# A change to a kernel

A Trainium2 kernel in raw Bass. Each change is traced through the code before it is run; then its result is given, and at the end why.

## The inputs

From the reference program:

~~~python
D_MODEL = 1024
BATCH = 1
SEQ = 512
DEPTH = 2
DEC_BATCH = 8
DEC_SEQ = 4
PAST_LEN = 2048
PAGE_SIZE = 128
N_EVEN = (DEPTH + 1) // 2
N_ODD = DEPTH // 2
D_SCONV = D_MODEL // 2
SCONV_W = 3
RET_HEADS = 4
RET_DK = (D_MODEL // 2) // RET_HEADS
RET_DV = RET_DK
RET_CHUNK = 128
ROPE_BASE = 10000.0
NSA_HEADS = 16
NSA_KV = 4
NSA_GROUP = NSA_HEADS // NSA_KV
NSA_DH = D_MODEL // NSA_HEADS
CMP_LEN = 32
CMP_STRIDE = 16
CMP_HIDDEN = 2 * NSA_DH
SLC_BLOCK = 64
SLC_TOPN = 16
WINDOW = 512
Q_BLOCK = 128
D_FF = 256 * ((8 * D_MODEL // 3 + 255) // 256)
FFN_W = 3
ALPHA = (2.0 * DEPTH) ** 0.25
BETA = (8.0 * DEPTH) ** -0.25
LN_EPS = 1e-5
NEG_INF = -1e30
FORCE_BONUS = 1e4
EVEN_SPLITS = [D_SCONV, D_SCONV, D_SCONV, RET_HEADS * RET_DK, RET_HEADS * RET_DK, RET_HEADS * RET_DV, RET_HEADS * RET_DV]
D_IN_EVEN = sum(EVEN_SPLITS)
D_MIX_EVEN = D_SCONV + RET_HEADS * RET_DV
ODD_SPLITS = [NSA_HEADS * NSA_DH] + [NSA_KV * NSA_DH] * 6 + [3 * NSA_HEADS]
~~~

The reference program's inputs, by name, type and shape:

~~~text
x_prompt: float32 [1, 512, 1024]
x_sample: float32 [8, 4, 1024]
state_sconv: float32 [1, 8, 2, 512]
state_ret: float32 [1, 8, 4, 128, 128]
cache_cmp_k: float32 [1, 160, 128, 4, 64]
cache_cmp_v: float32 [1, 160, 128, 4, 64]
cache_slc_k: float32 [1, 160, 128, 4, 64]
cache_slc_v: float32 [1, 160, 128, 4, 64]
cache_win_k: float32 [1, 8, 512, 4, 64]
cache_win_v: float32 [1, 8, 512, 4, 64]
state_ffn_conv: float32 [2, 8, 2, 2816]
page_table: int32 [8, 16]
w_in_even: float32 [1, 1024, 3584]
sconv_w: float32 [1, 3, 512]
sconv_b: float32 [1, 512]
ret_gn_g: float32 [1, 512]
w_out_even: float32 [1, 1024, 1024]
w_in_odd: float32 [1, 1024, 2608]
cmp_pe: float32 [1, 2, 32, 64]
cmp_w1: float32 [1, 2, 2048, 128]
cmp_w2: float32 [1, 2, 128, 64]
w_out_odd: float32 [1, 1024, 1024]
ln_mix_g: float32 [2, 1024]
ln_mix_b: float32 [2, 1024]
ffn_w_up: float32 [2, 1024, 5632]
ffn_conv_w: float32 [2, 3, 2816]
ffn_conv_b: float32 [2, 2816]
ffn_w_down: float32 [2, 2816, 1024]
ln_ffn_g: float32 [2, 1024]
ln_ffn_b: float32 [2, 1024]
~~~

## The kernel

This version passes the check below. Parts that the changes do not touch are left out, as marked.

~~~python
from contextlib import ExitStack
import numpy as np
import concourse.bass as bass
from concourse import mybir
F32 = mybir.dt.float32
F32R = mybir.dt.float32r
I32 = mybir.dt.int32
ALU = mybir.AluOpType
ACT = mybir.ActivationFunctionType
AX = mybir.AxisListType
MAP = 53080
D = 1024
SEQ, NB, NT = 512, 8, 4
NS = NB * NT
T = SEQ + NS
HT = T // 2
KC = D // 128
# ... lines 18 to 30 left out
ALPHA = 4.0 ** 0.25
# ... lines 32 to 37 left out
PB, SB = {}, {}
_p = _s = 0
for _n, _a, _b in GEMMS:
    PB[_n], SB[_n] = _p, _s // 2
# ... lines 42 to 45 left out
        self.sem, self.n = sem, len(names)
# ... lines 47 to 49 left out
def layout_consts():
# ... lines 51 to 63 left out
    scale = 128 ** -0.5
# ... lines 65 to 76 left out
    row = np.arange(128)
# ... lines 78 to 94 left out
    c["earlier"] = np.tile((j[None, :] < j[:, None]).astype(float).reshape(1, -1), (128, 1))
# ... lines 96 to 107 left out
def build(nc, A):
    ctx = ExitStack()
    with ctx:
        def sem(name):
            return ctx.enter_context(nc.semaphore(name))
        ptab = ctx.enter_context(nc.sbuf_tensor("ptab", [1, NB * NPG], I32))
        ps = ctx.enter_context(nc.psum_tensor("ps", [128, 8, 512], F32))
        map_at = (nc.sbuf_base + 31) // 32 * 32
        WG = KC * 48
        BIG_AT = 2 * KC * T
# ... lines 118 to 123 left out
        F = [place("big", BIG_AT, RING_AT, F32), place("ring", RING_AT, SLOTS_AT, F32), place("slots", SLOTS_AT, GATES_AT, F32),
# ... lines 125 to 136 left out
        def as_f32(v):
            return v.bitcast(F32)
        def by_chunk(v, k):
            return v.rearrange("p (k t) -> p k t", k=k)
        xhs, xls = (by_chunk(span(R, k * KC * T, KC * T), KC) for k in range(2))
        big, bigs = (by_chunk(span(v, BIG_AT, 28 * T), 28) for v in (F, R))
# ... lines 143 to 156 left out
        K = {}
# ... lines 158 to 168 left out
        eps = alloc(1)
# ... lines 170 to 195 left out
        def ln_row(r, k):
            return big[:, (20, 24, 16, 24)[r] + k, :]
# ... lines 198 to 200 left out
        pieces = sem("pieces")
        freed = [sem(f"freed{s}") for s in range(2)]
# ... lines 203 to 205 left out
        x0_hi, x0_lo = sem("x0_hi"), sem("x0_lo")
        mix_hi, mix_lo = sem("mix_hi"), sem("mix_lo")
        att_hi, att_lo = sem("att_hi"), sem("att_lo")
        wg_hi, wg_lo = sem("wg_hi"), sem("wg_lo")
        hid_hi, hid_lo = sem("hid_hi"), sem("hid_lo")
        ln_hi = sem("ln_hi")
        w1_in = sem("w1_in")
# ... lines 213 to 219 stand in the diff
        def half(v):
            return v.rearrange("p (h t) -> p h t", h=2)
# ... lines 222 to 251 stand in the diff
        RD = Steps(sem("rope_dve"), ["sin", "cos", "add"])
        RP = Steps(sem("ret_pe"), ["kT", "vT", "sc", "o", "kv"])
        RV = Steps(sem("ret_dve"), ["kn", "st", "qd", "state"])
        RA = Steps(sem("ret_act"), ["vn", "o"])
        SP_ = Steps(sem("rets_pe"), ["kT", "vT", "sc", "o"])
        SV = Steps(sem("rets_dve"), ["kn", "st", "qd", "vb"])
        SA = Steps(sem("rets_act"), ["vn", "o"])
# ... lines 259 to 278 left out
        ATT_H, ATT_L = 8, 20
# ... lines 280 to 327 left out
        NA = Steps(sem("prep_act"), ["sig", "V0", "V2", "C", "Bk", "hk", "Bv", "hv"])
# ... lines 329 to 332 left out
        class Units:
            def __init__(self, names):
                self.sem = {k: sem(f"unit_{k}") for k in names.split()}
            def done(self, eng, name, R, u):
                eng.wait_ge(self.sem[name], R * 8 + (u + 1 + LEAD.get(name, 0)))
        UN = Units("s t o e ta dm cm mx my rc fa p tb")
# ... lines 339 to 367 left out
        def feed_in1(eng, part, take):
            def body(i, scale, last=False):
                for q in range(4):
                    if not (last and q >= 2):
                        part(PB["in1"] + i * 4 + (q + 2), (q + 2) % 4, PB["in1"] // 4 + i + ((q + 2) // 4 + 1), 1024)
                    take(i, q, scale)
# ... lines 374 to 386 left out
        def NSA_PE(pe, product):
# ... lines 388 to 418 left out
            for v in range(2):
# ... lines 420 to 424 left out
                for part in range(2):
                    bank = (6, 0)[v] + part
# ... lines 427 to 612 left out
                        if t == 15:
                            mm.then_inc(XP.sem, 1)
                pe.wait_ge(XD.sem, XD.at("pv", r))
                for g in range(2):
                    mm = pe.transpose(ps[:, 7, 256 + g * 128:384 + g * 128], sc_w[:, g * 128:(g + 1) * 128], K["ident"])
                mm.then_inc(XP.sem, 1)
            pair(0)
# ... lines 620 to 626 stand in the diff
            act.activation(gate_t.rearrange("p (h t) -> p h t", h=2), ps[0:48, 4:6, 0:HT], ACT.Sigmoid).then_inc(NA.sem, 1)
            for t in (0, 2):
                act.wait_ge(NP.sem, NP.at(f"V{t}"))
                act.activation(v_nat_p[:, :, t, :], ps[:, t, :].rearrange("p (v n) -> p v n", v=2), ACT.Copy).then_inc(NA.sem, 1)
            act.wait_ge(freed[1], SB["out1"])
            for g in range(4):
                for par in range(2):
                    src = big[64 * (g % 2):64 * (g % 2) + 64, KVR + 2 + g // 2, 0:SEQ].rearrange("p (n c r) -> p r c n", c=8, r=2)
                    op = act.activation(c_p[64 * par:64 * par + 64, 1, :, g, :], src[:, par, :, :], ACT.Copy)
            op.then_inc(NA.sem, 1)
            for v in range(2):
                act.wait_ge(NP.sem, NP.at(("k1", "v1")[v]))
                act.wait_ge(ND.sem, ND.at(f"cb{v}"))
                act.activation(bs_p, ps[:, (7, 1)[v], 0:128].rearrange("p (g n) -> p g n", g=4), ACT.Identity,
                               bias=cbias[:, v:v + 1]).then_inc(NA.sem, 1)
                act.wait_ge(ND.sem, ND.at(("prek", "prev")[v]))
                act.activation(hid_p[:, :, 0:31], hid_p[:, :, 0:31], ACT.Gelu_apprx_tanh).then_inc(NA.sem, 1)
            def q_copy(row, gp):
                act.activation(q_st[gp].unsqueeze(1), big[:, bass.ds(row, 1), 0:SEQ], ACT.Copy).then_inc(q_in, 1)
            def e(R, u):
# ... lines 647 to 651 left out
                for k in range(2):
                    act.activation(prob[:, g2, 512 * k:512 * k + n], ps[:, 2 * g2 + k, 0:n], ACT.Exp,
                                   bias=nmax[:, g2, k + 1:k + 2], accum_out=rsum[:, g2, k + 1:k + 2])
                act.activation(prob_c[:, u % 4, 0:31], prob_c[:, u % 4, 0:31], ACT.Exp,
                               bias=nmax[:, g2, 0:1], accum_out=rsum[:, g2, 0:1]).then_inc(UN.sem["e"], 1)
            def ta(R, u):
# ... lines 658 to 660 left out
                act.activation(pt_b[u % 2][:, 0:8, :].rearrange("p (k t) n -> p k (t n)", k=2)[:, :, 0:n], ps[:, 5:7, 0:n],
                               ACT.Copy).then_inc(UN.sem["ta"], 1)
            def round_(i, gp, last):
# ... lines 664 to 666 left out
                elif not last:
                    q_copy(i + 1, 0)
                for u in U:
                    if not last or u < 7:
# ... lines 671 to 674 left out
                act.activation(big[:, bass.ds(i + 4 * gp, 1), 0:SEQ], ps[:, 7, :].unsqueeze(1), ACT.Copy).then_inc(out_free, 1)
# ... lines 676 to 685 left out
            def pair(r):
                def first(c):
# ... lines 688 to 691 left out
                    act.activation(bs_s[b], ps[:, 2 * b + 1, :], ACT.Identity, bias=cbias[:, c // 2:c // 2 + 1]).then_inc(XA.sem, 1)
# ... lines 693 to 698 left out
                act.activation(pc[:, 0:NCMP], ps[:, 6, 0:NCMP], ACT.Exp, bias=s_nm[:, 0:1], accum_out=s_sum[:, 0:1]).then_inc(XA.sem, 1)
                first(2)
                act.wait_ge(XD.sem, XD.at("smx", r))
                act.activation(sc_s, sc_s, ACT.Exp, bias=s_nm[:, 1:2], accum_out=s_sum[:, 1:2]).then_inc(XA.sem, 1)
                act.wait_ge(XD.sem, XD.at("wmx", r))
                act.activation(sc_w, sc_w, ACT.Exp, bias=s_nm[:, 2:3], accum_out=s_sum[:, 2:3]).then_inc(XA.sem, 1)
                first(3)
                act.wait_ge(XP.sem, XP.at("tc", r))
                act.activation(pt_c[0:NCMP, :], ps[0:NCMP, 6, 256:384], ACT.Copy).then_inc(XA.sem, 1)
                act.wait_ge(XP.sem, XP.at("tw", r))
                act.activation(pt4(4), ps[:, 5, :], ACT.Copy)
                act.activation(pt_fw[0:32, :], ps[0:32, 4, 128:256], ACT.Copy).then_inc(XA.sem, 1)
# ... lines 711 to 876 left out
                ve.wait_ge(XP.sem, XP.at("po", r))
# ... lines 878 to 891 left out
        def NSA_POOL(po, stores, hist_store):
# ... lines 893 to 909 left out
            def pair(r):
# ... lines 911 to 922 left out
                for b in range(2):
                    po.dma_start(win_k[:, b, :, :], A["win_k"][bass.ds(r * 2 + b, 1), :, :, :].rearrange("a p g n -> (a p) g n")).then_inc(win_in, 16)
                    for q in range(2):
                        po.dma_start(big[:, 12 + 2 * b + q, 0:512].rearrange("p (t n) -> p t n", t=2),
                                     A["win_v"][bass.ds(r * 2 + b, 1), 2 * q:2 * q + 2, :, :].rearrange("a t p n -> p (a t) n")).then_inc(win_in, 16)
# ... lines 928 to 945 left out
            with po.Fori(1, 4) as r:
# ... lines 947 to 952 left out
        def _(sp):
            def piece(n, s, src, size):
                if not (isinstance(n, int) and n < 4):
                    sp.wait_ge(w_lo, n - 3)
                sp.dma_start(raw[s][:, 0:size], src).then_inc(w_in[s], 16)
            def stream(name, first=False):
                w = A["w_" + name]
                count = dict((g[0], g[1]) for g in GEMMS)[name]
                if name.startswith("down"):
                    with sp.Fori(0, 2) as i:
                        for q in range(12):
                            m, part = q // 3, q % 3
                            size = (8, 8, 6)[part] * 128
                            piece(PB[name] + i * 12 + q, q % 4,
                                  w[bass.ds(i * 4 + m, 1), :, part * 1024:part * 1024 + size].rearrange("m p n -> (m p) n"), size)
                    return
                start = 0
                if first:
                    for s in range(4):
                        piece(s, s, w[s], 1024)
                        if s == 0:
                            for k in range(0, KC, 2):
                                sp.dma_start(big[:, 20 + k:22 + k, :], A["xT"][:, k:k + 2, :]).then_inc(x_in[k // 2], 16)
                    start = 1
                if name == "out1":
                    piece(PB[name], 0, w[0], 1024)
                    sp.wait_ge(XD.sem, XD.at("ov", 3))
                    for s in range(1, 4):
                        piece(PB[name] + s, s, w[s], 1024)
                    start = 1
                with sp.Fori(start, count // 4) as i:
                    for s in range(4):
                        piece(PB[name] + i * 4 + s, s, w[bass.ds(i * 4 + s, 1), :, :].rearrange("m p n -> (m p) n"), 1024)
            stream("in0", True)
            for name in ("out0", "up0", "down0"):
                stream(name)
# ... lines 989 to 994 stand in the diff
                for k in range(ks):
                    if ready:
                        ready(k)
                    for w_part, v_part in ((0, 0), (0, 1), (1, 0)):
                        for h in range(2):
                            mm = pe.matmul(ps[:, 2 * psum_set + h, 0:HT], split[:, slot % 2, w_part, k * 128:(k + 1) * 128],
                                           rhs(k)[v_part][:, h * HT:(h + 1) * HT],
# ... lines 1002 to 1012 stand in the diff
                            pe.wait_ge(hid_lo, FC * layer + (8, 16, FC)[part])
                            if part == 0:
# ... lines 1015 to 1020 stand in the diff
                        pe.wait_ge(w_lo, PB[name] + i * 4 + (s + 1))
                        if not (peeled and name == "in0") or s >= 2:
                            pe.wait_ge(freed[s % 2], SB[name] + i * 2 + s // 2)
# ... lines 1024 to 1029 stand in the diff
                with pe.Fori(1 if ready else 0, rolled) as i:
# ... lines 1031 to 1047 stand in the diff
                return lambda k: pe.wait_ge(ln_x, 8 * r + k + 1)
            def rope_gap(n):
                if n >= 2:
                    pe.wait_ge(RD.sem, RD.at("sin", n - 2))
                for h in range(2):
                    mm = pe.matmul(ps[:, 4 + 2 * (n % 2) + h, 0:HT], K["swap"], big[:, n, h * HT:(h + 1) * HT],
                                   start=True, stop=True)
# ... lines 1055 to 1116 left out
            def retention_gap(g):
                if g == 0:
                    pe.wait_ge(early_in, 16)
                    pe.wait_ge(freed[0], 4)
                    pe.wait_ge(freed[1], 4)
# ... lines 1122 to 1124 left out
                elif g < 12:
                    if g == 4:
                        pe.wait_ge(consts_in, 32)
                        pe.wait_ge(RD.sem, RD.at("add", 7))
                        pe.wait_ge(freed[0], 6)
                        pe.wait_ge(freed[1], 6)
# ... lines 1131 to 1138 left out
            product("in0", x_parts, lambda k: pe.wait_ge(x0_lo, k + 1), retention_gap)
# ... lines 1140 to 1148 left out
            pe.wait_ge(freed[0], 14)
            pe.wait_ge(freed[1], 14)
            for h in range(RH):
                if h:
                    pe.wait_ge(GN["cen"], h)
                for u in range(2):
                    mm = pe.matmul(ps[:, 4 + u, 0:HT], K["mean_h"], big[:, QZ + h, u * HT:(u + 1) * HT], start=True, stop=True)
                mm.then_inc(GN["mean"], 1)
                state_product(h)
                at = 6 if h % 2 == 0 else 2
                pe.wait_ge(GN["sq"], h + 1)
                if h >= 2:
                    pe.wait_ge(GN["std"], h - 1)
                for u in range(2):
                    mm = pe.matmul(ps[:, at + u, 0:HT], K["mean_h"], gn_sq[h % 2][:, u * HT:(u + 1) * HT], start=True, stop=True)
# ... lines 1164 to 1179 stand in the diff
                act.wait_ge(w_in[s], 16 * turn)
                if not (isinstance(n, int) and (n < 2 or n in (PB["out1"], PB["out1"] + 1))):
                    act.wait_ge(pieces, n - 1)
                act.activation(split[:, s % 2, 0, 0:size], raw[s][:, 0:size], ACT.Copy).then_inc(w_hi, 1)
            def take_even(name, i, s, scale=1.0):
                act.wait_ge(pieces, PB[name] + i * 4 + (s + 1))
                act.activation(half2(big[:, bass.ds(i * 4 + s, 1), :]), pset(0), ACT.Copy, scale=scale).then_inc(freed[0], 1)
            def half2(v):
                return v.rearrange("p a (h t) -> p (a h) t", h=2)
            hi(0, 0, 1)
            for k in range(KC):
                act.wait_ge(x_in[k // 2], 16)
                act.activation(xhs[:, k, :], big[:, 20 + k, :], ACT.Copy).then_inc(x0_hi, 1)
            hi(1, 1, 1)
# ... lines 1194 to 1200 left out
            def retention_gap(g):
                if 4 <= g < 12 and g % 2 == 0:
# ... lines 1203 to 1206 left out
                    act.activation(v_nat[:, :], ps[:, 5, :], ACT.Copy).then_inc(RA.sem, 1)
                elif 4 <= g < 12:
                    c = (g - 4) // 2
                    act.wait_ge(RP.sem, RP.at("o", c))
                    act.activation(big[:, QZ:QZ + 4, c * 128:c * 128 + 128], ps[:, 7, :].rearrange("p (h n) -> p h n", h=4),
                                   ACT.Copy).then_inc(RA.sem, 1)
                elif g == 12:
                    act.wait_ge(SP_.sem, SP_.at("vT"))
                    act.wait_ge(RP.sem, RP.at("kv", 3))
                    act.activation(v_nat[0:32, :], ps[0:32, 5, :], ACT.Copy).then_inc(SA.sem, 1)
                elif g == 13:
                    act.wait_ge(SP_.sem, SP_.at("o"))
                    act.activation(big[:, QZ:QZ + 4, SEQ:T], ps[:, 7, 0:128].rearrange("p (h n) -> p h n", h=4),
                                   ACT.Copy).then_inc(SA.sem, 1)
            feed(act, hi, "in0", lambda i, q: take_even("in0", i, q) if q % 2 == 0 else None, gap=retention_gap)
            act.wait_ge(nsa_in, 32)
            act.activation(wg_h.rearrange("p k n -> p (k n)"), wg, ACT.Copy).then_inc(wg_hi, 1)
            act.wait_ge(freed[1], 14)
# ... lines 1225 to 1227 left out
            act.activation(bigs[:, MIX_H:MIX_H + 4, :], big[:, HZ:HZ + 4, :], ACT.Copy).then_inc(mix_hi, 1)
            act.wait_ge(pool_set, 1)
            def head_hi(h):
                act.wait_ge(GN["mul"], h + 1)
                act.activation(bigs[:, MIX_H + 4 + h, :], big[:, QZ + h, :], ACT.Copy).then_inc(mix_hi, 1)
            def gn_square(h):
# ... lines 1234 to 1236 left out
                act.activation(gn_sq[h % 2], big[:, QZ + h, :], ACT.Square).then_inc(GN["sq"], 1)
            def gn_std(h):
# ... lines 1239 to 1242 left out
                act.activation(half(gn_sd[h % 2]), ps[:, at:at + 2, 0:HT], ACT.Sqrt, bias=eps[:, 0:1]).then_inc(GN["std"], 1)
            gn_square(0)
            gn_square(1)
            gn_std(0)
            gn_std(1)
            for h in range(2, RH):
                gn_square(h)
                head_hi(h - 2)
# ... lines 1251 to 1269 stand in the diff
                def row(jb, u, peeled):
                    j = jb * 2 + u
                    hi(PB[name] + jb * 4 + (2 * u + 2), (2 * u + 2) % 4, PB[name] // 4 + jb + (1 + (u + 1) // 2))
                    if not peeled:
                        act.wait_ge(fd.sem, fd.at("c2", j + base - 2))
                        act.wait_ge(fp.sem, fp.at("out", j + base - 2))
                    act.activation(ffn_a[:, u, 2:2 + HT], ps[:, 0, 0:HT], ACT.Copy)
                    act.activation(ffn_a[:, u, 2 + HT:SO], ps[:, 1, 0:SEQ - HT], ACT.Copy)
                    act.activation(ffn_a[:, u, SO:CW].rearrange("p (b w) -> p b w", b=NB)[:, :, 2:6],
                                   ps[:, 1, SEQ - HT:HT].rearrange("p (b w) -> p b w", b=NB), ACT.Copy).then_inc(freed[0], 1)
                def gelu(jb, u, peeled):
                    j = jb * 2 + u
                    act.wait_ge(fd.sem, fd.at("c2", j + base))
                    if not peeled:
                        act.wait_ge(freed[1], SB[name] + j - 1)
# ... lines 1285 to 1288 left out
                    hi(PB[name] + jb * 4 + (2 * u + 3), (2 * u + 3) % 4, PB[name] // 4 + jb + (1 + (u + 1) // 2))
                    act.wait_ge(freed[1], SB[name] + j + 1)
                    act.activation(bigs[:, bass.ds(j, 1), :], big[:, 22 + u:23 + u, :], ACT.Copy).then_inc(hid_hi, 1)
                row(0, 0, True)
                gelu(0, 0, True)
                row(0, 1, True)
                gelu(0, 1, True)
                with act.Fori(1, FC // 2) as jb:
                    row(jb, 0, False)
# ... lines 1298 to 1317 stand in the diff
                ve.wait_ge(w_hi, n + 1)
                ve.tensor_tensor(split[:, s % 2, 1, 0:size], raw[s][:, 0:size], as_f32(split[:, s % 2, 0, 0:size]),
                                 ALU.subtract).then_inc(w_lo, 1)
            def take_odd(name, i, s, scale=None):
                ve.wait_ge(pieces, PB[name] + i * 4 + (s + 1))
                dst = big[:, bass.ds(i * 4 + s, 1), :].rearrange("p a (h t) -> p (a h) t", h=2)
                if scale is None:
                    ve.tensor_copy(dst, pset(1)).then_inc(freed[1], 1)
                else:
                    ve.tensor_scalar(dst, pset(1), scale, None, ALU.mult).then_inc(freed[1], 1)
            lo(0, 0, 1)
            for k in range(KC):
                ve.wait_ge(x0_hi, k + 1)
                ve.tensor_tensor(xls[:, k, :], big[:, 20 + k, :], as_f32(xhs[:, k, :]), ALU.subtract).then_inc(x0_lo, 1)
            lo(1, 1, 1)
# ... lines 1333 to 1336 left out
            def rope_gap(n):
                ve.wait_ge(rope_pe, n + 1)
                if n:
                    ve.wait_ge(RD.sem, RD.at("add", n - 1))
                ve.tensor_tensor(half(rope_t), ps[:, 4 + 2 * (n % 2):6 + 2 * (n % 2), 0:HT], half(K["rope_sin"]),
                                 ALU.mult).then_inc(RD.sem, 1)
                ve.tensor_tensor(big[:, n, :], big[:, n, :], K["rope_cos"], ALU.mult).then_inc(RD.sem, 1)
                ve.wait_ge(RD.sem, RD.at("cos", n))
                ve.tensor_tensor(big[:, n, :], big[:, n, :], rope_t, ALU.add).then_inc(RD.sem, 1)
            def scores_gap(c):
# ... lines 1347 to 1350 left out
                ve.tensor_tensor(by_head(k_nat), by_head(ps[:, 4, :]),
                                 K["kdec"].unsqueeze(2).to_broadcast([128, RH, 128]), ALU.mult).then_inc(RV.sem, 1)
                ve.wait_ge(RP.sem, RP.at("sc", c))
                ve.tensor_tensor(s_dec, ps[:, 6, :], K["decay"], ALU.mult).then_inc(RV.sem, 1)
                ve.tensor_tensor(by_head(q_dec), big[:, QZ:QZ + 4, tok], by_head(K["qdec"]), ALU.mult).then_inc(RV.sem, 1)
            def state_gap(c):
# ... lines 1357 to 1361 left out
                for h in range(RH):
                    hs = slice(h * 128, h * 128 + 128)
                    op = ve.scalar_tensor_tensor(out=state[:, hs], in0=state[:, hs], scalar=float(gam[h]),
                                                 in1=ps[:, 4, hs], op0=ALU.mult, op1=ALU.add)
                op.then_inc(RV.sem, 1)
            def sample_scores_gap():
                ve.wait_ge(SP_.sem, SP_.at("kT"))
                ve.tensor_tensor(k_nat[0:32, :].rearrange("p (h n) -> p h n", h=RH), ps[0:32, 4, :].rearrange("p (h n) -> p h n", h=RH),
                                 K["kdec_s"][0:32, :].unsqueeze(2).to_broadcast([32, RH, 128]), ALU.mult).then_inc(SV.sem, 1)
                ve.wait_ge(SP_.sem, SP_.at("sc"))
                ve.tensor_tensor(s_dec[0:32, 0:128], ps[0:32, 6, 0:128], K["decay_s"][0:32, :], ALU.mult).then_inc(SV.sem, 1)
                ve.tensor_tensor(q_dec[:, 0:128].rearrange("p (h n) -> p h n", h=RH), big[:, QZ:QZ + 4, SEQ:T],
                                 K["qdec_s"].rearrange("p (h n) -> p h n", h=RH), ALU.mult).then_inc(SV.sem, 1)
            def retention_gap(g):
                if g == 0:
                    ve.wait_ge(early_in, 16)
                    ve.wait_ge(freed[0], 4)
                    ve.wait_ge(freed[1], 4)
# ... lines 1380 to 1382 left out
                elif g < 12:
                    if g == 4:
                        ve.wait_ge(RD.sem, RD.at("add", 7))
# ... lines 1386 to 1392 left out
            def spread_values(h):
                if h:
                    ve.wait_ge(kv_s, 2 * h)
                ve.tensor_tensor(v_blk[0:32, :].rearrange("p (b e) -> p b e", b=NB),
                                 v_nat[0:32, h * 128:(h + 1) * 128].unsqueeze(1).to_broadcast([32, NB, 128]),
                                 K["seq_of"][0:32, :].unsqueeze(2).to_broadcast([32, NB, 128]), ALU.mult).then_inc(SV.sem, 1)
            def new_states(h):
                for u in range(2):
# ... lines 1401 to 1403 left out
                    ve.scalar_tensor_tensor(out=st, in0=st, scalar=float(gam4[h]),
                                            in1=ps[:, (2 * h + u) % 2, :].rearrange("p (b e) -> p b e", b=4),
                                            op0=ALU.mult, op1=ALU.add).then_inc(st_s, 1)
# ... lines 1407 to 1409 left out
            ve.tensor_tensor(bigs[:, MIX_L[0]:MIX_L[3] + 1, :], big[:, HZ:HZ + 4, :], as_f32(bigs[:, MIX_H:MIX_H + 4, :]),
                             ALU.subtract).then_inc(mix_lo, 1)
            ve.wait_ge(wg_hi, 1)
            ve.tensor_tensor(wg_l.rearrange("p k n -> p (k n)"), wg, as_f32(wg_h.rearrange("p k n -> p (k n)")), ALU.subtract).then_inc(wg_lo, 1)
            def head_lo(h):
                ve.wait_ge(mix_hi, 2 + h)
                ve.tensor_tensor(bigs[:, MIX_L[4 + h], :], big[:, QZ + h, :], as_f32(bigs[:, MIX_H + 4 + h, :]),
                                 ALU.subtract).then_inc(mix_lo, 1)
            def gn_center(h):
                o = big[:, QZ + h, :]
                ve.wait_ge(GN["mean"], h + 1)
                ve.tensor_tensor(half(o), half(o), ps[:, 4:6, 0:HT], ALU.subtract).then_inc(GN["cen"], 1)
# ... lines 1422 to 1426 left out
            for h in range(RH):
# ... lines 1428 to 1432 left out
                ve.scalar_tensor_tensor(out=o, in0=o, scalar=K["gn_g"][:, h:h + 1], in1=sd, op0=ALU.mult,
                                        op1=ALU.mult).then_inc(GN["nrm"], 1)
                ve.wait_ge(GN["nrm"], h + 1)
                ve.wait_ge(gn_gate, 1)
                ve.tensor_tensor(o, o, big[:, GZ + h, :], ALU.mult).then_inc(GN["mul"], 1)
                if h:
                    head_lo(h - 1)
                if h + 1 < RH:
                    new_states(h + 1)
                if h + 2 < RH:
# ... lines 1443 to 1477 stand in the diff
                cw = K["fconv"].rearrange("p (l c w) -> p l c w", l=2, c=FC)[:, layer, :, :]
                def row(jb, u, peeled):
                    j = jb * 2 + u
                    a, c = ffn_a[:, u, :], ffn_c[:, u, 0:CO]
                    w = cw[:, bass.ds(j, 1), :].rearrange("p a w -> p (a w)")
                    lo(PB[name] + jb * 4 + (2 * u + 2), (2 * u + 2) % 4, None)
                    ve.wait_ge(freed[0], SB[name] + j + 1)
                    ve.wait_ge(fp.sem, fp.at("in", j + base))
                    if not peeled:
                        ve.wait_ge(fa.sem, j + base - 1)
                    ve.tensor_scalar(c, a[:, 0:CO], w[:, 0:1], w[:, 3:4], ALU.mult, ALU.add).then_inc(fd.sem, 1)
                    for q in (1, 2):
                        ve.wait_ge(fd.sem, fd.at(f"c{q - 1}", j + base))
                        ve.scalar_tensor_tensor(out=c, in0=a[:, q:q + CO], scalar=w[:, q:q + 1], in1=c,
                                                op0=ALU.mult, op1=ALU.add).then_inc(fd.sem, 1)
                    lo(PB[name] + jb * 4 + (2 * u + 3), (2 * u + 3) % 4, None)
                    ve.wait_ge(pieces, PB[name] + jb * 4 + (2 * u + 2))
                    ve.wait_ge(fa.sem, j + base + 1)
                    h = big[:, 22 + u, :]
                    ve.tensor_tensor(half(h), half(ffn_g[:, u, :]), pset(1), ALU.mult).then_inc(freed[1], 1)
                    ve.wait_ge(hid_hi, j + base + 1)
                    ve.tensor_tensor(hid_l[:, bass.ds(j, 1), :], h.unsqueeze(1), as_f32(bigs[:, bass.ds(j, 1), :]),
                                     ALU.subtract).then_inc(hid_lo, 1)
                row(0, 0, True)
                row(0, 1, True)
                with ve.Fori(1, FC // 2) as jb:
                    row(jb, 0, False)
                    row(jb, 1, False)
            norm(0, "out0")
            ffn(0)
            ve.wait_ge(hist_store, 16 * 4)
            norm(1, "down0")
            NSA_DVE(ve, take_odd, lo)
            norm(2, "out1")
            ffn(1)
            ve.wait_ge(hist_store, 16 * 5)
            norm(3, "down1")
        @block.gpsimd
        def _(po):
            po.memset(eps, EPS).then_inc(pool_set, 1)
# ... lines 1518 to 1523 left out
            for c in range(4):
# ... lines 1525 to 1530 left out
                po.wait_ge(freed[c % 2], 11 + c // 2)
                po.tensor_tensor(conv_u[:, 2:SO], C_[:, 0:SEQ], H_[:, 0:SEQ], ALU.mult).then_inc(ya.sem, 1)
                po.tensor_tensor(us[:, :, 2:6], sample(C_), sample(H_), ALU.mult).then_inc(ya.sem, 1)
                po.wait_ge(ya.sem, ya.at("us", c))
                po.tensor_scalar(conv_c[:, 0:CO], conv_u[:, 0:CO], sw[:, c, 0:1], sw[:, c, 3:4], ALU.mult, ALU.add).then_inc(ya.sem, 1)
                for q in (1, 2):
                    po.tensor_scalar(conv_d, conv_u[:, q:q + CO], sw[:, c, q:q + 1], None, ALU.mult).then_inc(ya.sem, 1)
                    po.wait_ge(ya.sem, ya.at(f"t{q}", c))
                    po.tensor_tensor(conv_c[:, 0:CO], conv_c[:, 0:CO], conv_d, ALU.add).then_inc(ya.sem, 1)
# ... lines 1540 to 1542 left out
                po.wait_ge(freed[c % 2], 13 + c // 2)
                po.tensor_tensor(H_[:, 0:SEQ], conv_c[:, 0:SEQ], B_[:, 0:SEQ], ALU.mult).then_inc(ya.sem, 1)
                po.tensor_tensor(sample(H_), conv_sample(conv_c), sample(B_), ALU.mult).then_inc(ya.sem, 1)
            po.wait_ge(ya.sem, ya.at("ys", 3))
            po.dma_start(A["o_sconv"], sconv_out).then_inc(hist_store, 16)
            po.wait_ge(RV.sem, RV.at("state", 3))
            po.dma_start(A["o_ret_p"], state).then_inc(hist_store, 16)
            po.wait_ge(st_s, 8)
            po.dma_start(A["o_ret_s"], ret_states).then_inc(hist_store, 16)
            stores = 3
            def sums(r, name, stores):
                po.wait_ge(hist_store, 16 * stores)
# ... lines 1555 to 1567 stand in the diff
                po.wait_ge(hist_store, 16 * stores)
                po.wait_ge(ln_x, 8 * (2 * layer + 1))
                po.memset(ffn_a[:, 0, 0:2], 0.0).then_inc(ffn_zero, 1)
                po.memset(ffn_a[:, 1, 0:2], 0.0).then_inc(ffn_zero, 1)
                po.dma_start(ffn_hist, A["state_ffn"][layer]).then_inc(hist_load, 16)
                po.wait_ge(ffn_zero, 2 * layer + 2)
                po.wait_ge(hist_load, 16 * (layer + 1))
                def row(jb, u, peeled):
                    j = jb * 2 + u
                    s = ffn_a[:, u, SO:CW].rearrange("p (b w) -> p b w", b=NB)
                    if not peeled:
                        po.wait_ge(fd.sem, fd.at("c2", j + base - 2))
                        po.wait_ge(fp.sem, fp.at("out", j + base - 2))
                    po.tensor_copy(s[:, :, 0:2], ffn_hist[:, bass.ds(j, 1), :, :].rearrange("p a b w -> p (a b) w")).then_inc(fp.sem, 1)
                    po.wait_ge(freed[0], SB[name] + j + 1)
                    fo = ffn_out[:, bass.ds(j, 1), :]
                    po.tensor_copy(fo[:, :, 0:2].rearrange("p a w -> p (a w)"), ffn_a[:, u, SEQ:SEQ + 2])
                    po.tensor_copy(fo[:, :, 2:18].rearrange("p a (b w) -> p (a b) w", b=NB), s[:, :, 4:6]).then_inc(fp.sem, 1)
                row(0, 0, True)
                row(0, 1, True)
                with po.Fori(1, FC // 2) as jb:
                    row(jb, 0, False)
                    row(jb, 1, False)
                po.wait_ge(fp.sem, fp.at("out", base + FC - 1))
                po.dma_start(A["o_ffn"][layer], ffn_out).then_inc(hist_store, 16)
                return stores + 1
            sums(0, "out0", stores)
            stores = ffn(0, stores)
            sums(1, "down0", stores)
            stores = NSA_POOL(po, stores, hist_store)
            sums(2, "out1", stores)
            stores = ffn(1, stores)
            sums(3, "down1", stores)
            po.wait_ge(hist_store, 16 * stores)
OUTS = {
    "o_x": (128, KC, T), "o_sconv": (128, 4, 18), "o_ret_p": (128, RH * 128), "o_ret_s": (128, NB, RH, 128),
# ... lines 1604 to 1613 left out
def kernel(**inputs):
    import concourse.bacc as bacc
    from concourse.bass_utils import run_bass_kernel_spmd
    I = {k: np.asarray(v) for k, v in inputs.items()}
    A = {}
# ... lines 1619 to 1647 left out
    ln_g = np.stack([I["ln_mix_g"][0], I["ln_ffn_g"][0], I["ln_mix_g"][1], I["ln_ffn_g"][1]])
    ln_b = np.stack([I["ln_mix_b"][0], I["ln_ffn_b"][0], I["ln_mix_b"][1], I["ln_ffn_b"][1]])
# ... lines 1650 to 1654 left out
        A[n] = p.reshape(NPHYS, 8, 8, 2, 4, 64).transpose(0, 3, 5, 2, 4, 1).reshape(NPHYS, 128, 256)
# ... lines 1656 to 1688 left out
~~~

## The check

Each version is built for the chip and then run in the instruction-level simulator with its race detector on. The run must end, and the outputs must be finite and agree with the reference within bounds. A version can fail by a data race, a semaphore race, a deadlock, NaN or inf, wrong values, a read of memory that it has not written, or a refusal by the build. The simulator fills memory that was never written with NaN and refuses most reads of bytes that still belong to an earlier tile.

## Change 1, to the kernel above

~~~diff
--- before.py
+++ after.py
@@ -213,7 +213,11 @@
         hist_in = sem("hist_in")
         ln_sum, ln_mean, ln_cen, ln_sq, ln_var, ln_std, ln_rs, ln_nrm, ln_x = (
             sem(n) for n in ("ln_sum", "ln_mean", "ln_cen", "ln_sq", "ln_var", "ln_std", "ln_rs", "ln_nrm", "ln_x"))
-        ln_zero = sem("ln_zero")
+        ln_first, ln_shift_sum, ln_shift, ln_z01, ln_w = (
+            sem(n) for n in ("ln_first", "ln_shift_sum", "ln_shift", "ln_z01", "ln_w"))
+        ln_sqs, ln_delta, ln_dd, ln_v, ln_cen_pool = (
+            sem(n) for n in ("ln_sqs", "ln_delta", "ln_dd", "ln_v", "ln_cen_pool"))
+        CEN_DVE = 3
         nsa_in = sem("nsa_in")
         out_done = sem("out_done")
         pool_set = sem("pool_set")
@@ -222,30 +226,31 @@
         def half1(v):
             return v.rearrange("p a (h t) -> p (a h) t", h=2)
         GAPS = 16
-        def feed(eng, part, name, take, stop=False, gap=None):
+        def feed(eng, part, name, take, gap=None):
             down = name.startswith("down")
             per = 12 if down else 4
             bodies = dict((g[0], g[1]) for g in GEMMS)[name] // per
-            def body(i, last):
+            def body(i):
                 for q in range(per):
-                    if not (last and q >= per - 2):
-                        part(PB[name] + i * per + (q + 2), (q + 2) % 4, PB[name] // 4 + i * (per // 4) + ((q + 2) // 4 + 1),
-                             768 if down and (q + 2) % 3 == 2 else 1024)
+                    part(PB[name] + i * per + (q + 2), (q + 2) % 4, PB[name] // 4 + i * (per // 4) + ((q + 2) // 4 + 1),
+                         768 if down and (q + 2) % 3 == 2 else 1024)
                     if take:
                         take(i, q)
                     if gap and isinstance(i, int):
                         gap(i * per + q - (bodies * per - GAPS))
             if gap:
                 with eng.Fori(0, bodies - GAPS // per) as i:
-                    body(i, False)
+                    body(i)
                 for i in range(bodies - GAPS // per, bodies):
-                    body(i, False)
+                    body(i)
                 return
-            with eng.Fori(0, bodies - stop) as i:
-                body(i, False)
-            if stop:
-                body(bodies - 1, True)
-        y_done = sem("y_done")
+            with eng.Fori(0, bodies) as i:
+                body(i)
+        def next_piece(name, n):
+            down = name.startswith("down")
+            return (PB[name] + n + 2, (n + 2) % 4, PB[name] // 4 + ((n + 2) // 4 + 1), 768 if down and (n + 2) % 3 == 2 else 1024)
+        def square_row(r, m):
+            return big[:, (0, 22, 0, 22)[r] + m % 2, :]
         def pset(s):
             return ps[:, 2 * s:2 * s + 2, 0:HT]
         rope_pe = sem("rope_pe")
@@ -620,7 +625,7 @@
             with pe.Fori(1, 4) as r:
                 pair(r)
             pe.wait_ge(XD.sem, XD.at("ov", 3))
-            product("out1", lambda k: (bigs[:, ATT_H + k, :], bigs[:, ATT_L + k, :]), lambda k: pe.wait_ge(att_lo, 1 + k // 4))
+            product("out1", lambda k: (bigs[:, ATT_H + k, :], bigs[:, ATT_L + k, :]), lambda k: pe.wait_ge(att_lo, 1 + k // 4), shift=2)
         def NSA_ACT(act, take, hi):
             feed_in1(act, hi, lambda i, q, scale: take("in1", i, q, scale) if q % 2 == 0 else None)
             act.wait_ge(NP.sem, NP.at("gate"))
@@ -989,6 +994,10 @@
             NSA_SP(sp, stream)
             for name in ("up1", "down1"):
                 stream(name)
+            for m in range(0, KC, 2):
+                sp.wait_ge(ln_hi, 24 + m + 2)
+                sp.dma_start(A["o_x"][:, m:m + 2, :], big[:, m:m + 2, :]).then_inc(out_done, 16)
+            sp.wait_ge(out_done, 16 * (KC // 2))
         @block.tensor
         def _(pe):
             def stripe(psum_set, slot, ks, rhs, start, stop, ready=None):
@@ -1002,11 +1011,11 @@
                                            start=start and k == 0 and w_part + v_part == 0,
                                            stop=stop and k == ks - 1 and w_part == 1)
                 return mm
-            def product(name, rhs, ready=None, gap=None):
+            def product(name, rhs, ready=None, gap=None, shift=None):
                 count = dict((g[0], g[1]) for g in GEMMS)[name]
                 if name.startswith("down"):
                     layer = int(name[-1])
-                    with pe.Fori(0, 2) as i:
+                    for i in range(2):
                         for q in range(12):
                             m, part = q // 3, q % 3
                             pe.wait_ge(w_lo, PB[name] + i * 12 + (q + 1))
@@ -1015,6 +1024,8 @@
                                 pe.wait_ge(freed[m % 2], SB[name] + i * 2 + m // 2)
                             stripe(m % 2, q % 4, (8, 8, 6)[part], lambda k: rhs(part * 8 + k),
                                    part == 0, part == 2).then_inc(pieces, 1)
+                            if i == 0 and q == 5:
+                                shift_sum(1 + 2 * layer)
                     return
                 def four(i, peeled, gap=None):
                     for s in range(4):
@@ -1024,6 +1035,8 @@
                         stripe(s % 2, s, KC, rhs, True, True, ready if peeled and s == 0 else None).then_inc(pieces, 1)
                         if gap:
                             gap(i * 4 + s - (count - GAPS))
+                        if shift is not None and peeled and s == 1:
+                            shift_sum(shift)
                 if ready:
                     four(0, True)
                 rolled = (count - (GAPS if gap else 0)) // 4
@@ -1031,17 +1044,22 @@
                     four(i, False)
                 for i in range(rolled, count // 4):
                     four(i, False, gap)
-            def norm_sums(r):
-                pe.wait_ge(ln_sum, 8 * (r + 1))
+            def mean_of(bank, row, start=True, stop=True):
                 for h in range(2):
-                    mm = pe.matmul(ps[:, 4 + h, 0:HT], K["mean_d"], ln_row(r, 0)[:, h * HT:(h + 1) * HT], start=True, stop=True)
-                mm.then_inc(ln_mean, 1)
-                for m in range(KC):
-                    pe.wait_ge(ln_sq, 8 * r + m + 1)
-                    for h in range(2):
-                        mm = pe.matmul(ps[:, 6 + h, 0:HT], K["mean_d"], big[:, m, h * HT:(h + 1) * HT],
-                                       start=m == 0, stop=m == KC - 1)
-                mm.then_inc(ln_var, 1)
+                    mm = pe.matmul(ps[:, bank + h, 0:HT], K["mean_d"], row[:, h * HT:(h + 1) * HT], start=start, stop=stop)
+                return mm
+            def shift_sum(r):
+                pe.wait_ge(ln_first, 2 * r + 1)
+                mean_of(4, y[:, 0, :]).then_inc(ln_shift_sum, 1)
+            def norm_sums(r, name):
+                pe.wait_ge(ln_sum, 6 * (r + 1))
+                mean_of(4, ln_row(r, 0), stop=False)
+                pe.wait_ge(ln_sqs, 6 * (r + 1))
+                mean_of(6, ln_row(r, 2), stop=False)
+                pe.wait_ge(freed[1], SB[name] + 4)
+                mean_of(4, y[:, KC - 1, :], start=False).then_inc(ln_mean, 1)
+                pe.wait_ge(ln_sq, 8 * r + 8)
+                mean_of(6, square_row(r, KC - 1), start=False).then_inc(ln_var, 1)
             def x_parts(k):
                 return xhs[:, k, :], xls[:, k, :]
             def normed(r):
@@ -1164,16 +1182,16 @@
                 mm.then_inc(GN["var"], 1)
             pe.wait_ge(st_s, 8)
             product("out0", lambda k: (bigs[:, MIX_H + k, :], bigs[:, MIX_L[k], :]),
-                    lambda k: pe.wait_ge(mix_lo, 1 if k < 4 else k - 2))
-            norm_sums(0)
+                    lambda k: pe.wait_ge(mix_lo, 1 if k < 4 else k - 2), shift=0)
+            norm_sums(0, "out0")
             for layer in range(2):
                 product(f"up{layer}", x_parts, normed(2 * layer))
                 product(f"down{layer}", lambda k: (bigs[:, k, :], hid_l[:, k, :]))
-                norm_sums(2 * layer + 1)
+                norm_sums(2 * layer + 1, f"down{layer}")
                 if layer == 0:
                     product("in1", x_parts, normed(1))
                     NSA_PE(pe, product)
-                    norm_sums(2)
+                    norm_sums(2, "out1")
         @block.scalar
         def _(act):
             def hi(n, s, turn, size=1024):
@@ -1251,19 +1269,38 @@
                 gn_std(h)
             head_hi(RH - 2)
             head_hi(RH - 1)
-            def norm(r):
+            def norm(r, name):
+                pp = 3 if name.startswith("down") else 1
+                shift, delta = ln_row(r, 3), ln_row(r, 0)
+                def square(m):
+                    if m < 2:
+                        act.wait_ge(ln_z01, 2 * r + m + 1)
+                    else:
+                        act.wait_ge(freed[m % 2], SB[name] + m // 2 + 1)
+                        act.wait_ge(ln_sqs, 6 * r + max(1, m - 2))
+                    act.activation(square_row(r, m), y[:, m, :], ACT.Square).then_inc(ln_sq, 1)
+                for n in range(8 * pp):
+                    if n + 1 < 8 * pp and (r < 3 or n + 2 < 8 * pp):
+                        hi(*next_piece(name, n))
+                    if n % pp < pp - 1:
+                        continue
+                    if n // pp == 1:
+                        act.wait_ge(ln_shift_sum, r + 1)
+                        act.activation(half(shift), ps[:, 4:6, 0:HT], ACT.Copy, scale=8.0).then_inc(ln_shift, 1)
+                        square(0)
+                    if n // pp >= 1:
+                        square(n // pp)
+                act.wait_ge(ln_mean, r + 1)
+                act.activation(half(shift), ps[:, 4:6, 0:HT], ACT.Square).then_inc(ln_dd, 1)
+                act.activation(half(delta), ps[:, 4:6, 0:HT], ACT.Copy).then_inc(ln_delta, 1)
+                act.wait_ge(ln_v, r + 1)
+                act.activation(ln_row(r, 1), ln_row(r, 1), ACT.Sqrt, bias=eps[:, 0:1]).then_inc(ln_std, 1)
+                if r < 3:
+                    hi(*next_piece(name, 8 * pp - 1))
                 for m in range(KC):
-                    act.wait_ge(ln_cen, 8 * r + m + 1)
-                    act.activation(big[:, m, :], y[:, m, :], ACT.Square).then_inc(ln_sq, 1)
-                act.wait_ge(ln_var, r + 1)
-                act.activation(half(ln_row(r, 1)), ps[:, 6:8, 0:HT], ACT.Sqrt, bias=eps[:, 0:1]).then_inc(ln_std, 1)
-                for m in range(KC):
-                    g, b = (K[v][:, 8 * r + m:8 * r + m + 1] for v in ("ln_g", "ln_b"))
                     act.wait_ge(ln_nrm, 8 * r + m + 1)
-                    op = act.activation(big[:, m, :], y[:, m, :], ACT.Identity, scale=g, bias=b)
-                    if r < 3:
-                        op = act.activation(xhs[:, m, :], y[:, m, :], ACT.Identity, scale=g, bias=b)
-                    op.then_inc(ln_hi, 1)
+                    act.activation(xhs[:, m, :] if r < 3 else big[:, m, :], y[:, m, :], ACT.Identity,
+                                   bias=K["ln_b"][:, 8 * r + m:8 * r + m + 1]).then_inc(ln_hi, 1)
             def ffn(layer):
                 name = f"up{layer}"
                 base = layer * FC
@@ -1298,20 +1335,13 @@
                     gelu(jb, 0, False)
                     row(jb, 1, False)
                     gelu(jb, 1, False)
-            feed(act, hi, "out0", None)
-            norm(0)
+            norm(0, "out0")
             ffn(0)
-            feed(act, hi, "down0", None)
-            norm(1)
+            norm(1, "down0")
             NSA_ACT(act, take_even, hi)
-            feed(act, hi, "out1", None)
-            norm(2)
+            norm(2, "out1")
             ffn(1)
-            feed(act, hi, "down1", None, True)
-            norm(3)
-            act.wait_ge(ln_hi, 32)
-            act.dma_start(A["o_x"], big[:, 0:KC, :]).then_inc(out_done, 16)
-            act.wait_ge(out_done, 16)
+            norm(3, "down1")
         @block.vector
         def _(ve):
             def lo(n, s, turn, size=1024):
@@ -1443,35 +1473,67 @@
                     spread_values(h + 2)
                     gn_center(h + 2)
             head_lo(RH - 1)
-            def residual(name, stop=False):
+            def norm(r, name):
                 pp = 3 if name.startswith("down") else 1
-                def take(i, q):
-                    if q % pp != pp - 1:
-                        return
-                    m = q // pp
-                    ve.wait_ge(pieces, PB[name] + i * 4 * pp + (q + 1))
-                    row, rh, rl = (v[:, bass.ds(i * 4 + m, 1), :] for v in (y, xhs, xls))
-                    ve.scalar_tensor_tensor(out=half1(row), in0=half1(as_f32(rh)), scalar=float(ALPHA), in1=pset(m % 2),
-                                            op0=ALU.mult, op1=ALU.add).then_inc(freed[m % 2], 1)
-                    ve.wait_ge(freed[m % 2], SB[name] + i * 2 + (m // 2 + 1))
-                    ve.scalar_tensor_tensor(out=row, in0=as_f32(rl), scalar=float(ALPHA), in1=row,
-                                            op0=ALU.mult, op1=ALU.add).then_inc(y_done, 1)
-                feed(ve, lo, name, take, stop)
-            def norm(r, name):
-                residual(name, r == 3)
+                shift = ln_row(r, 3)
+                def first_rows(m):
+                    ve.wait_ge(pieces, PB[name] + (m + 1) * pp)
+                    ve.scalar_tensor_tensor(out=half(y[:, m, :]), in0=half(as_f32(xhs[:, m, :])), scalar=float(ALPHA), in1=pset(m),
+                                            op0=ALU.mult, op1=ALU.add).then_inc(freed[m], 1)
+                    ve.wait_ge(freed[m], SB[name] + 1)
+                    ve.scalar_tensor_tensor(out=y[:, m, :], in0=as_f32(xls[:, m, :]), scalar=float(ALPHA), in1=y[:, m, :],
+                                            op0=ALU.mult, op1=ALU.add).then_inc(ln_first, 1)
+                def shifted(m):
+                    ve.scalar_tensor_tensor(out=y[:, m, :], in0=as_f32(xls[:, m, :]), scalar=float(ALPHA), in1=shift,
+                                            op0=ALU.mult, op1=ALU.subtract).then_inc(ln_w, 1)
+                    ve.wait_ge(ln_w, 12 * r + 2 * (m - 2) + 1)
+                    ve.scalar_tensor_tensor(out=y[:, m, :], in0=as_f32(xhs[:, m, :]), scalar=float(ALPHA), in1=y[:, m, :],
+                                            op0=ALU.mult, op1=ALU.add).then_inc(ln_w, 1)
+                for n in range(8 * pp):
+                    if n + 1 < 8 * pp and (r < 3 or n + 2 < 8 * pp):
+                        lo(*next_piece(name, n))
+                    if n % pp < pp - 1:
+                        continue
+                    m = n // pp
+                    if m < 2:
+                        first_rows(m)
+                    else:
+                        ve.wait_ge(pieces, PB[name] + (m + 1) * pp)
+                        ve.wait_ge(ln_w, 12 * r + 2 * (m - 2) + 2)
+                        ve.tensor_tensor(half(y[:, m, :]), half(y[:, m, :]), pset(m % 2), ALU.add).then_inc(freed[m % 2], 1)
+                    if m == 1:
+                        ve.wait_ge(ln_shift, r + 1)
+                        ve.wait_ge(ln_first, 2 * r + 2)
+                        for k in range(2):
+                            ve.tensor_tensor(y[:, k, :], y[:, k, :], shift, ALU.subtract).then_inc(ln_z01, 1)
+                    if 1 <= m < KC - 1:
+                        shifted(m + 1)
+                def center(m):
+                    ve.tensor_tensor(half(y[:, m, :]), half(y[:, m, :]), ps[:, 4:6, 0:HT], ALU.subtract).then_inc(ln_cen, 1)
                 ve.wait_ge(ln_mean, r + 1)
-                for m in range(KC):
-                    ve.tensor_tensor(half(y[:, m, :]), half(y[:, m, :]), ps[:, 4:6, 0:HT], ALU.subtract).then_inc(ln_cen, 1)
+                center(0)
+                center(1)
+                ve.wait_ge(ln_var, r + 1)
+                ve.wait_ge(ln_dd, r + 1)
+                ve.tensor_tensor(half(ln_row(r, 1)), ps[:, 6:8, 0:HT], half(shift), ALU.subtract).then_inc(ln_v, 1)
+                center(2)
                 ve.wait_ge(ln_std, r + 1)
                 ve.reciprocal(ln_row(r, 1), ln_row(r, 1)).then_inc(ln_rs, 1)
                 ve.wait_ge(ln_rs, r + 1)
-                ve.wait_ge(ln_sq, 8 * r + 8)
                 for m in range(KC + 1):
                     if m < KC:
-                        ve.tensor_tensor(y[:, m, :], y[:, m, :], ln_row(r, 1), ALU.mult).then_inc(ln_nrm, 1)
+                        if m < CEN_DVE:
+                            ve.wait_ge(ln_cen, CEN_DVE * r + m + 1)
+                        else:
+                            ve.wait_ge(ln_cen_pool, (KC - CEN_DVE) * r + m - CEN_DVE + 1)
+                        ve.scalar_tensor_tensor(out=y[:, m, :], in0=y[:, m, :], scalar=K["ln_g"][:, 8 * r + m:8 * r + m + 1],
+                                                in1=ln_row(r, 1), op0=ALU.mult, op1=ALU.mult).then_inc(ln_nrm, 1)
                     if m and r < 3:
                         ve.wait_ge(ln_hi, 8 * r + m)
-                        ve.tensor_tensor(xls[:, m - 1, :], big[:, m - 1, :], as_f32(xhs[:, m - 1, :]), ALU.subtract).then_inc(ln_x, 1)
+                        ve.scalar_tensor_tensor(out=xls[:, m - 1, :], in0=y[:, m - 1, :], scalar=K["ln_b"][:, 8 * r + m - 1:8 * r + m],
+                                                in1=as_f32(xhs[:, m - 1, :]), op0=ALU.add, op1=ALU.subtract).then_inc(ln_x, 1)
+                if r < 3:
+                    lo(*next_piece(name, 8 * pp - 1))
             def ffn(layer):
                 name = f"up{layer}"
                 base = layer * FC
@@ -1555,13 +1617,21 @@
                 if r:
                     po.wait_ge(ln_mean, r)
                 po.wait_ge(pieces, PB[name] + 1)
-                po.memset(ln_row(r, 0), 0.0).then_inc(ln_zero, 1)
-                po.wait_ge(ln_zero, r + 1)
-                for m in range(KC):
-                    po.wait_ge(y_done, 8 * r + m + 1)
-                    if m:
-                        po.wait_ge(ln_sum, 8 * r + m)
-                    po.tensor_tensor(ln_row(r, 0), ln_row(r, 0), y[:, m, :], ALU.add).then_inc(ln_sum, 1)
+                total, squares = ln_row(r, 0), ln_row(r, 2)
+                po.wait_ge(ln_z01, 2 * r + 2)
+                po.tensor_tensor(total, y[:, 0, :], y[:, 1, :], ALU.add).then_inc(ln_sum, 1)
+                po.wait_ge(ln_sq, 8 * r + 2)
+                po.tensor_tensor(squares, square_row(r, 0), square_row(r, 1), ALU.add).then_inc(ln_sqs, 1)
+                for m in range(2, KC - 1):
+                    po.wait_ge(freed[m % 2], SB[name] + m // 2 + 1)
+                    po.wait_ge(ln_sum, 6 * r + m - 1)
+                    po.tensor_tensor(total, total, y[:, m, :], ALU.add).then_inc(ln_sum, 1)
+                    po.wait_ge(ln_sq, 8 * r + m + 1)
+                    po.wait_ge(ln_sqs, 6 * r + m - 1)
+                    po.tensor_tensor(squares, squares, square_row(r, m), ALU.add).then_inc(ln_sqs, 1)
+                po.wait_ge(ln_delta, r + 1)
+                for m in range(CEN_DVE, KC):
+                    po.tensor_tensor(y[:, m, :], y[:, m, :], total, ALU.subtract).then_inc(ln_cen_pool, 1)
             def ffn(layer, stores):
                 name = f"up{layer}"
                 base = layer * FC
~~~

### Trace

1. The hunks, in order.
- Semaphores: `ln_zero` goes, ten `ln_*` names come, and `CEN_DVE = 3`.
- `feed` loses `stop`; `y_done` goes; `next_piece` and `square_row` (rows 0/1 or 22/23 of `big`) are new.
- `out1` gets `shift=2`.
- SP stores `o_x` in four DMAs, waiting on `ln_hi` and counting on `out_done`.
- PE `product`: the down loop is unrolled and `shift_sum` is inserted (banks 4, 5).
- PE `norm_sums`: two-matmul groups in banks 4, 5 and 6, 7; its callers pass names.
- ACT `norm`: `hi` feed, shift copy, squares, two reads of banks 4, 5, Sqrt, bias-only Identity; its `o_x` store goes.
- DVE `norm`: shifted residual, three `center` calls, variance, gain, `xls`.
- Pool `sums`: `total`, `squares`, and centring of rows 3 to 7.

2. Are the weight pieces the same? The old index `i * per + (q + 2)` equals `n + 2`. Since `per` is 4 or 12, slot, turn and size agree: n = 21 of a down gives 23 % 3 = 2, size 768. For r = 3, n = 22 and 23 are skipped, as `stop` did. For r < 3 the last piece, PB + 8pp + 1, is deferred. ACT issues it after Sqrt, needing `pieces` ≥ PB + 8pp, already reached. DVE issues it after the last `ln_x`. The next product needs it only for its second stripe, so no cycle forms.

3. Does `shift_sum` block the product? For out0, PE finishes s = 1 and waits `ln_first` ≥ 1. DVE at n = 0 runs `lo` of piece 2, whose `hi` needs `pieces` ≥ PB + 1, then `first_rows(0)`. Both are available. ACT at n = 1 runs `hi` of piece 3, then waits `ln_shift_sum`, which PE gives without further input. For down0, `shift_sum(1)` follows q = 5, and `first_rows(0)` runs at n = 2 after `lo` of piece 4, needing `pieces` ≥ PB + 3. Progress holds in both shapes.

4. Semaphore counts per norm.
- `ln_sum` and `ln_sqs`: 1 + 5 (m = 2 to 6) = 6, matching `6 * (r + 1)`.
- `ln_w`: `shifted(2)` to `shifted(7)`, two each, 12. Row 2 waits 1 then 2, row 7 waits 11 then 12.
- `ln_sq` 8, `ln_first` 2, `ln_z01` 2, `ln_cen` 3, `ln_cen_pool` 5.
- `freed[1]` reaches SB + 4 at row 7, the value PE waits for.
- `out_done` is awaited only at the full 64.

Each new compute semaphore has one incrementing engine, and every wait value is produced.

5. Reuse of the two square rows. `square(2)` and `square(3)` overwrite the rows that Pool's first add reads, and wait `ln_sqs` ≥ 6r + 1. `square(4)` overwrites row 2's square, read at count 2, and waits 2. `square(7)` waits 5, the count of Pool's m = 5 add. ACT's feed now depends on Pool reaching `sums`; the printed Pool work before it needs nothing from this product. `NSA_POOL` is mostly left out.

6. Do the new scratch rows hit live data?
- r = 1 and 3: FC = 2816 / 128 = 22, so the hidden high parts fill rows 0 to 21. Rows 22 and 23 are last read by the `hid_lo` subtraction, awaited by PE at part 2 before `ln_z01`. Rows 26 and 27 lie beyond.
- r = 2: `ATT_H, ATT_L = 8, 20` leave rows 0, 1 and 16 to 19 outside the operands.
- r = 0: the values of `MIX_H` and `MIX_L` and the placement of `y` are left out.

Every new row is written under its own name before its first read.

7. Are the writes to `shift`, `delta` and `y` ordered?
- ACT overwrites `shift` after `ln_mean`. The last DVE read, in `shifted(7)`, precedes its `ln_w` wait, the add that raises `freed[1]`, and PE's final matmul.
- `delta` overwrites `ln_row(r, 0)` after `ln_mean`. The Trainium skill, "TensorE: Matmul & The Clock Gate", states that matmuls complete in program order, so PE's earlier read is over.
- `center(0)` to `center(2)` follow `ln_mean`, issued after PE's wait for `ln_sqs` ≥ 6(r + 1), which implies squares 0 to 6 are done.
- Pool's write of row 7 follows `ln_delta`, raised by an ACT instruction queued two places behind `square(7)`. This one rests on ACT's queue alone and is noted as a weaker point.
- `y[:, 0, :]` is shifted only after `ln_shift`, hence after PE's read.

8. Arithmetic and operands. Taking `mean_d` as the 1/1024 averaging matrix that the old code needs, `scale=8.0` makes the mean of row 0. The mean of the shifted rows is total of rows 0 to 6 plus row 7. The variance is the mean square minus `delta` squared. The gain moves to DVE, and `xls` is `y + b - xhs`. Each DVE instruction has at most one PSUM input and Pool touches SBUF only. The groups in banks 4, 5 and 6, 7 each open with `start=True` in their own bank. The result matches the old formula.

9. PE writes to banks 4, 5. The `start=True` matmul of `norm_sums` waits `ln_sum`, which follows `ln_z01`, which follows `ln_shift`, so ACT's shift copy is finished. PE's last write to banks 6, 7 overlaps only reads of banks 4, 5.

10. Who reads banks 4, 5 after `ln_mean`? ACT:
`act.wait_ge(ln_mean, r + 1)`, then `act.activation(half(shift), ps[:, 4:6, 0:HT], ACT.Square)` and `act.activation(half(delta), ps[:, 4:6, 0:HT], ACT.Copy)`.
DVE: `ve.wait_ge(ln_mean, r + 1)`, then `center(0)` and `center(1)`, each with `ps[:, 4:6, 0:HT]` as second input.
At r = 0 one increment, `ln_mean` = 1, releases both engines. Both read all 128 partitions of both banks. Is there an ordering wait? DVE's wait on `ln_dd` comes after `center(1)`. DVE never waits on `ln_delta`, so `center(2)` is also unordered against the Copy. ACT's next wait, `ln_v`, comes after both its reads, and it no longer waits on `ln_cen`. Before the change DVE alone read these banks here. The Trainium skill, "PSUM — Partial Sum Buffer", states that two engines on one bank and quadrant at once raise a collision error, a ScalarE read against a VectorE read included, and that colliding readers mostly get wrong data. Nothing printed separates these accesses.

11. The final store. ACT writes `big[:, m, :]` at r = 3 with `ln_hi` = 25 to 32. SP waits 26, 28, 30 and 32 for row pairs 0, 2, 4 and 6, then for all four DMAs.

12. Weighing. Counts, progress, operands and arithmetic close. The unordered ScalarE and VectorE reads of banks 4 and 5 exist on every schedule, first in norm 0, and rank above the queue-only ordering of row 7 in step 7. The remaining doubt is whether the detector reports a conflict between two reads; if it does not, the version would likely pass. The forecast is a PSUM bank conflict just after `ln_mean` reaches 1.

Verdict before the run: it fails with a data race (chance of passing: 36 in 100).

### Result

The version failed with a data race.

~~~text
PsumBankConflict: PSUM bank conflict (core 0): Activation READ(ps) and the earlier DVE READ(ps) both use PSUM bank 4, partitions 0-31, and nothing orders them: the earlier instruction is DVE instruction #171 and engine Activation is only synchronized with DVE instructions through #169.
Prior Instruction I-10640 : DVE TensorTensor out=[dt.float32@slots_51_set+12576:[[16384, 128], [1, 544]]] in=[dt.float32@slots_51_set+12576:[[16384, 128], [1, 544]], dt.float32@ps_set+2048:[[4096, 128], [512, 2], [1, 272]]] op=AluOpType.subtract  update:S[ln_cen]++1
Current Instruction I-9096 : ACT Activation wait:S[ln_mean]>=1 out=[dt.float32@big_49_set+12512:[[15232, 128], [1, 544]]] in=[dt.float32@ps_set+2048:[[4096, 128], [512, 2], [1, 272]], 0, 1, 0] func=ActivationFunctionType.Square  update:S[ln_dd]++1
~~~

## Trying a fix

Step 10 found it: ACT's `Square`, released by `ln_mean` >= 1, meets DVE subtraction #171, a `center` call signalling `ln_cen`, in bank 4; ACT is synchronized only through #169. A repair must place all three `center` reads after both ACT reads; `ln_delta` already marks that point.

~~~diff
--- before.py
+++ after.py
@@ -1512,4 +1512,5 @@
                     ve.tensor_tensor(half(y[:, m, :]), half(y[:, m, :]), ps[:, 4:6, 0:HT], ALU.subtract).then_inc(ln_cen, 1)
                 ve.wait_ge(ln_mean, r + 1)
+                ve.wait_ge(ln_delta, r + 1)
                 center(0)
                 center(1)
~~~

`ln_delta` rises once per norm, on the Copy queued behind the Square, so its count r + 1 orders both ACT reads before every `center`. ACT reaches that Copy without needing any centred row, so no cycle forms. No count or space changes. The remaining risk is a second fault that stopped the run early from showing, in scratch rows or constant loads whose lines are left out; a pass is more likely than not. Chance of passing: 80 in 100.

The patched version passed the check.

The pass confirms that waiting on `ln_delta` orders the reads and deadlocks nothing. It cures the fault; the run was on a simulator, not on a chip. The order covers `center(2)` against the Copy too. "A repair must place all three `center` reads after both ACT reads" is too strong: DVE reading first, with ACT waiting on it, would order them as well. DVE could also read the SBUF copy `ln_row(r, 0)` after a wait on `ln_delta`, and then it would not read the banks at all.

## Why change 1 failed

The rule: two engines on one PSUM bank and quadrant must be ordered, reads included. The check enforces it, as the message shows, and the Trainium skill, "PSUM — Partial Sum Buffer", states it. In the earlier kernel the same DVE subtraction was safe because ACT's `norm` read only banks 6 and 7. On a chip (not run) overlapping reads would raise the collision error and mostly return wrong data, per that page.

The trace in hindsight. The forecast was right. Step 10 decided it and holds: it names both readers, what releases them and the `center(2)` read that also lacked an order against the Copy. The result settles the doubt of step 12: the detector reports two unordered reads. Step 6 rested on left-out lines for `MIX_H`, `MIX_L`, the placement of `y` and `FC`, inferred as 2816 / 128 = 22; step 5 on the left-out `NSA_POOL`; step 8 on an inferred `mean_d`. The row 7 ordering that step 7 called weaker stands unchanged in the patched version, which the simulator accepts.

To carry over. When a change adds an access to a PSUM bank that another engine also reads or writes, look for a chain of waits that orders the two; one semaphore value that releases both is a sign that there may be none. Accesses by two engines to one bank and quadrant, two reads included, need such an order in either direction, or one engine reads a copy in SBUF once it is written.
